# A change to a kernel

A Trainium2 kernel in Tile. Each change is traced through the code before it is run; then its result is given, and at the end why.

## The inputs

From the reference program:

~~~python
D_MODEL = 1024
BATCH = 1
SEQ = 512
DEPTH = 2
CHUNK = 64
Q_BLOCK = 128
MEM_LEN = 256
N_MIXERS = 2
ROPE_THETA = 500000.0
LN_EPS = 1e-5
DEEPNORM_ALPHA = (2.0 * DEPTH) ** 0.25
DEEPNORM_BETA = (8.0 * DEPTH) ** -0.25
DIFF_HEADS = 8
DIFF_HEAD_DIM = 64
DIFF_ROPE_DIM = DIFF_HEAD_DIM // 4
MLA_HEADS = 8
MLA_Q_RANK = 256
MLA_KV_RANK = 256
MLA_ROPE_DIM = 32
MLA_NOPE_DIM = 96
MLA_V_DIM = 128
IDX_HEADS = 16
IDX_DIM = 64
IDX_ROPE_DIM = IDX_DIM // 4
IDX_TOPK_MAX = 256
MEM_HEADS = 4
MEM_HEAD_DIM = D_MODEL // MEM_HEADS
N_GROUPS = 4
EXPERTS_PER_GROUP = 4
N_EXPERTS = N_GROUPS * EXPERTS_PER_GROUP
EXPERT_TOP_K = 2
EXPERT_FF = 512
N_DIFF_LAYERS = (DEPTH + 1) // 2
N_DSA_LAYERS = DEPTH // 2
kernel_name = "hybrid_diff_dsa_hmoe_deepnorm_encoder"
~~~

The reference program's inputs, by name, type and shape:

~~~text
x: float32 [1, 512, 1024]
mem: float32 [1, 256, 1024]
positions: int32 [1, 512]
a_w_in: float32 [1, 1024, 3072]
a_lambda: float32 [1, 4, 64]
a_subln_g: float32 [1, 128]
a_w_out: float32 [1, 1024, 1024]
b_w_in: float32 [1, 1024, 624]
b_q_norm_g: float32 [1, 256]
b_kv_norm_g: float32 [1, 256]
b_w_uq: float32 [1, 256, 1024]
b_w_qidx: float32 [1, 256, 1024]
b_w_uk: float32 [1, 8, 256, 96]
b_w_uv: float32 [1, 8, 256, 128]
b_w_out: float32 [1, 1024, 1024]
mem_w_kv: float32 [1024, 2048]
xa_w_q: float32 [2, 1024, 1024]
xa_w_out: float32 [2, 1024, 1024]
moe_w_group: float32 [2, 1024, 4]
moe_b_group: float32 [2, 4]
moe_w_expert: float32 [2, 1024, 16]
moe_b_expert: float32 [2, 16]
moe_w_gate: float32 [2, 16, 1024, 512]
moe_w_up: float32 [2, 16, 1024, 512]
moe_w_down: float32 [2, 16, 512, 1024]
ln_g: float32 [2, 3, 1024]
ln_b: float32 [2, 3, 1024]
~~~

## The kernel

This version passes the check below. Parts that the changes do not touch are left out, as marked.

~~~python
import math
import re
from contextlib import ExitStack
import numpy as np
import concourse.bass as bass
import concourse.tile as tile
from concourse import mybir
from concourse._compat import with_exitstack
from concourse.masks import make_identity
F32 = mybir.dt.float32
F32R = mybir.dt.float32r
F16 = mybir.dt.float16
BF16 = mybir.dt.bfloat16
I32 = mybir.dt.int32
AF = mybir.ActivationFunctionType
ALU = mybir.AluOpType
AX = mybir.AxisListType
ENG = mybir.EngineType
P = 128
D = 1024
KD = D // P
S = 512
NT = S // P
MEM = 256
FF = 512
NE = 16
CHUNK = 64
EPS = 1e-5
ALPHA = (2.0 * 2) ** 0.25
NEG = -1.0e30
TOPK = 128
CAP = 128
NONE = 600
BIG = 4096.0
NX = 6
S0 = 2
DBL = (5, 11)
HP = 400
FILL = [["q2"], ["v1", "q3"], ["q4"], ["v2", "q5"], ["m0", "q6"], ["v3", "q7"], ["m1", "m2"], ["m3"]]
NFIRST = 3
NSEC = 4
SCH = 1
PREST = 2
EX = 7
DSA = ("P0 P1 F0 P2 F1 q0 P3 F2 q1 F3 s0 s1 q2 s2 q3 s3 u0 u1 u2 u3 "
       "k0 k1 k2 k3 k4 k5 k6 k7 v0 v1 v2 v3 x1 a0 x2 a1 x3 a2 a3")
LNS = 768
WB = 6
RB = 3
MDEP = 6
TWO_PI = 2.0 * math.pi
C1 = 6.28125
C2 = float(np.float32(np.round((TWO_PI - C1) * 2.0 ** 19) / 2.0 ** 19))
C3 = float(np.float32(TWO_PI - C1 - C2))
RMAGIC = 1.5 * 2.0 ** 23
PI_IN = 3.1415925
IF_ENG = [ENG.PE, ENG.DVE, ENG.Activation, ENG.Pool, ENG.SP]
@with_exitstack
def encoder(ctx: ExitStack, tc: tile.TileContext, I, out, taps=None):
    nc = tc.nc
    taps = taps or {}
    const = ctx.enter_context(tc.tile_pool(name="const", bufs=1))
    sb = ctx.enter_context(tc.tile_pool(name="sb", bufs=2))
    ps = ctx.enter_context(tc.tile_pool(name="ps", bufs=2, space=bass.MemoryType.PSUM))
    dr = ctx.enter_context(tc.tile_pool(name="dr", bufs=1, space=bass.MemoryType.DRAM))
    def mm(name):
        return ps.tile([P, 512], F32, tag="mm", name=name, bufs=2)
    def tp(name):
        return ps.tile([P, 512], F32, tag="tp", name=name, bufs=2)
    def sc2(name):
        return ps.tile([P, 1024], F32, tag="sc", name=name, bufs=2)
    BUFS = dict(a=3, b=2, c=2, d=2, e=2, f=2, g=2)
    def t4(tag, name, shape=None, dtype=F32):
        return sb.tile(shape or [P, 1024], dtype, tag=tag, name=name, bufs=BUFS[tag])
    def t2(tag, name, shape=None, dtype=F32):
        return sb.tile(shape or [P, 512], dtype, tag=tag, name=name, bufs=BUFS[tag])
    def act8(name, shape, dtype=F32R):
        return sb.tile(shape, dtype, tag="act", name=name, bufs=8)
    def w8(name, shape, dtype=F32R):
        return sb.tile(shape, dtype, tag="W", name=name, bufs=WB)
    def r8(name, shape):
        return sb.tile(shape, F32, tag="R", name=name, bufs=RB)
    class Tall:
        def __init__(self, name, dtype=F32R):
            self.t = [act8(f"{name}{q}", [P, 4, S], dtype) for q in range(2)]
        def __call__(self, k, c=slice(0, S)):
            return self.t[k // 4][:, k % 4, c]
    def small(name, shape, dtype=F32, bufs=2):
        return sb.tile(shape, dtype, tag="_" + re.sub(r"\d+", "", name), name=name, bufs=bufs)
    def tap(name, t_ap):
        if name in taps:
            nc.sync.dma_start(taps[name], t_ap)
    ctx.enter_context(tc.manual_schedule(engines={ENG.SP, ENG.Pool}))
    ident = const.tile([P, P], F32, name="ident")
    make_identity(nc, ident)
    junk = const.tile([P, 1024], BF16, name="junk")
    iota = sb.tile([P, P], F32, tag="e", name="iotaw", bufs=BUFS["e"])
    nc.gpsimd.iota(iota, pattern=[[1, P]], base=0, channel_multiplier=0, allow_small_or_imprecise_dtypes=True)
    iota16 = const.tile([P, P], F16, name="iota16")
    nc.vector.tensor_copy(iota16, iota)
    pidx = const.tile([P, 1], F32, name="pidx")
    nc.gpsimd.iota(pidx, pattern=[[0, 1]], base=0, channel_multiplier=1, allow_small_or_imprecise_dtypes=True)
    tokm = const.tile([P, NT], F16, name="tokm")
    tokf = const.tile([P, NT], F32, name="tokf")
# ... lines 105 to 107 left out
    iotab = const.tile([P, P], F32, name="iotab")
    nc.vector.tensor_scalar(iotab, iota, BIG, None, op0=ALU.add)
    tri = const.tile([P, P], BF16, name="tri")
    nc.vector.tensor_scalar(tri, iota, pidx, None, op0=ALU.is_gt)
    iota_w = iota
    iota = const.tile([P, NE], F32, name="iota")
    nc.vector.tensor_copy(iota, iota_w[:, 0:NE])
    ones_b = const.tile([P, P], BF16, name="ones_b")
    nc.vector.memset(ones_b, 1.0)
    mrow = const.tile([1, P], BF16, name="mrow")
    nc.vector.memset(mrow[:, 0:CHUNK], NEG)
    nc.vector.memset(mrow[:, CHUNK:P], 0.0)
    mcol = const.tile([1, P], BF16, name="mcol")
    nc.vector.memset(mcol[:, 0:CHUNK], 0.0)
    nc.vector.memset(mcol[:, CHUNK:P], 1.0)
    posi = const.tile([P, NT], I32, name="posi")
    nc.gpsimd.dma_start(posi, I["positions"].rearrange("o (t p) -> p (o t)", p=P))
    CS = const.tile([P, NT, 32], F32, name="CS")
    SN = const.tile([P, NT, 32], F32, name="SN")
    CSD = const.tile([P, NT, 16], F32, name="CSD")
    SND = const.tile([P, NT, 16], F32, name="SND")
    def rope_tables():
        fr = const.tile([P, 16], F32, name="fr")
        freqs = (np.float64(500000.0) ** (-np.arange(16, dtype=np.float64) / 16.0)).astype(np.float32)
        for i in range(16):
            nc.gpsimd.memset(fr[:, i:i + 1], float(freqs[i]))
        posf = const.tile([P, NT], F32, name="posf")
        nc.vector.tensor_copy(posf, posi)
# ... lines 136 to 146 left out
        nc.vector.tensor_scalar(cang, ang, -1.0, None, op0=ALU.mult)
        nc.vector.tensor_tensor(cang, cang, ang, op=ALU.min)
        nc.vector.tensor_scalar(cang, cang, math.pi / 2, None, op0=ALU.add)
        nc.scalar.activation(SN[:, :, 16:32], ang, AF.Sin)
        nc.scalar.activation(CS[:, :, 0:16], cang, AF.Sin)
        nc.vector.tensor_copy(CS[:, :, 16:32], CS[:, :, 0:16])
        nc.vector.tensor_scalar(SN[:, :, 0:16], SN[:, :, 16:32], -1.0, None, op0=ALU.mult)
        nc.vector.tensor_copy(CSD, CS.rearrange("p t (n s) -> p t n s", s=2)[:, :, :, 0])
        nc.vector.tensor_copy(SND, SN.rearrange("p t (n s) -> p t n s", s=2)[:, :, :, 0])
    last_rsqrt = [None]
    def rsqrt(v, n, name):
        y = small("rsy" + name, [P, n])
        w = small("rsw" + name, [P, n])
        yi = small("rsi" + name, [P, n], I32)
        nc.vector.tensor_scalar(yi, v.bitcast(I32), 1, None, op0=ALU.logical_shift_right)
        nc.vector.tensor_scalar(y.bitcast(I32), yi, -1, 0x5F3759DF, op0=ALU.mult, op1=ALU.add)
        for _ in range(3):
            nc.vector.tensor_tensor(w, y, y, op=ALU.mult)
            nc.vector.scalar_tensor_tensor(w, w, -0.5, v, op0=ALU.mult, op1=ALU.mult)
            last_rsqrt[0] = nc.vector.scalar_tensor_tensor(y, w, 1.5, y, op0=ALU.add, op1=ALU.mult)
        return y
    def wsplit(raw, hi, lo, scale=None, chunks=1, eng=nc.vector):
        if scale is None:
            n = raw.shape[1] // chunks
            for c in (slice(j * n, j * n + n) for j in range(chunks)):
                nc.scalar.activation(hi[:, c], raw[:, c], AF.Copy)
                eng.tensor_tensor(lo[:, c], raw[:, c], hi[:, c].bitcast(F32), op=ALU.subtract)
        else:
            for k in range(raw.shape[1]):
                nc.scalar.activation(hi[:, k], raw[:, k], AF.Copy, scale=scale(k))
                nc.vector.scalar_tensor_tensor(lo[:, k], raw[:, k], scale(k), hi[:, k].bitcast(F32),
                                               op0=ALU.mult, op1=ALU.subtract)
        return hi, lo
    class Stream:
        def __init__(self):
            self.units, self.raw, self.n = [], {}, 0
        def add(self, name, src, shape=(P, 8, 256), scale=None, alloc=w8, depth=RB):
            loads = src if callable(src) else (lambda raw: [(raw, src)])
            self.units.append((name, loads, list(shape), scale, alloc, depth))
        def ahead(self, depth, q=nc.sync):
            for m in range(self.n, min(self.n + depth, len(self.units))):
                if m not in self.raw:
                    nm, loads, shape, _, alloc, _ = self.units[m]
                    self.raw[m] = r8(f"{nm}r", shape)
                    for sl, src in loads(self.raw[m]):
                        q.dma_start(sl, src)
        def get(self, name, chunks=1, eng=nc.vector):
            n = self.n
            nm, _, shape, scale, alloc, depth = self.units[n]
            assert nm == name, (nm, name)
            self.ahead(1)
            W = wsplit(self.raw[n], alloc(name + "h", shape), alloc(name + "l", shape), scale, chunks, eng)
            self.n += 1
            self.ahead(depth)
            return W
    U = Stream()
    def ts(t):
        return slice(t * P, (t + 1) * P)
    def mm3(o, terms):
        n = len(terms)
        for i, (lh, ll, rh, rl) in enumerate(terms):
            nc.tensor.matmul(o, lh, rh, start=i == 0, stop=False)
            nc.tensor.matmul(o, lh, rl, start=False, stop=False)
            nc.tensor.matmul(o, ll, rh, start=False, stop=i == n - 1)
    def split_evac(hi, lo, src):
        nc.scalar.activation(hi, src, AF.Copy)
        nc.vector.tensor_sub(lo, src, hi.bitcast(F32))
    def to_T(src, hT, t, name):
        pt = sc2(name)
        for k in range(8):
            nc.tensor.transpose(pt[:, k * P:(k + 1) * P], src[:, k * P:(k + 1) * P], ident)
        v = pt.rearrange("p (k n) -> p k n", k=8)
        c = slice(t * P, (t + 1) * P)
        for q in range(2):
            vq = v[:, 4 * q:4 * q + 4]
            if len(hT) == 2:
                split_evac(hT[0].t[q][:, :, c], hT[1].t[q][:, :, c], vq)
            elif q == 0:
                nc.scalar.activation(hT[0].t[q][:, :, c], vq, AF.Copy)
            else:
                nc.vector.tensor_copy(hT[0].t[q][:, :, c], vq)
    def rope(dst, src, cs, sn, n, half, name):
        c = cs.unsqueeze(1).to_broadcast([P, n, 2 * half])
        t1 = small("rpa", [P, n, 2 * half], bufs=1)
        t2 = small("rpb", [P, n, 2 * half], bufs=1)
        nc.vector.tensor_tensor(t1, src, c, op=ALU.mult)
        nc.vector.tensor_tensor(t2[:, :, 0:half], src[:, :, half:],
                                sn[:, 0:half].unsqueeze(1).to_broadcast([P, n, half]), op=ALU.mult)
        nc.vector.tensor_tensor(t2[:, :, half:], src[:, :, 0:half],
                                sn[:, half:].unsqueeze(1).to_broadcast([P, n, half]), op=ALU.mult)
        nc.vector.tensor_tensor(dst, t1, t2, op=ALU.add)
    gb_cache = {}
    def load_gb(i, j, q=nc.gpsimd):
        g = t4("a", f"g{i}{j}")
        q.dma_start(g, I["ln_g"][i, j].partition_broadcast(P))
        b = t4("a", f"b{i}{j}")
        q.dma_start(b, I["ln_b"][i, j].partition_broadcast(P))
        return g, b
    last_sq = [None]
    def ln_stats(hx, sums, name, eps=EPS):
        nmu = small(name + "m", [P, 1])
        if len(sums) == 2:
            nc.vector.tensor_scalar(nmu, sums[0], sums[1], -1.0 / D, op0=ALU.add, op1=ALU.mult)
        else:
            nc.vector.tensor_scalar(nmu, sums[0], -1.0 / D, None, op0=ALU.mult)
        ss = small(name + "s", [P, 1])
        last_sq[0] = nc.scalar.activation(junk, hx, AF.Square, bias=nmu, accum_out=ss)
        v = small(name + "v", [P, 1])
        nc.vector.tensor_scalar(v, ss, 1.0 / D, eps, op0=ALU.mult, op1=ALU.add)
        return nmu, rsqrt(v, 1, name)
    def ln_scale(hx, nmu, gb):
        nc.vector.scalar_tensor_tensor(hx, hx, nmu, gb[0], op0=ALU.add, op1=ALU.mult)
    def ln_shift(hx, rstd, gb):
        c = slice(0, LNS)
        last = nc.vector.scalar_tensor_tensor(hx[:, c], hx[:, c], rstd, gb[1][:, c], op0=ALU.mult, op1=ALU.add)
        if LNS < D:
            c = slice(LNS, D)
            nc.gpsimd.tensor_scalar(hx[:, c], hx[:, c], rstd, None, op0=ALU.mult)
            nc.gpsimd.tensor_tensor(hx[:, c], hx[:, c], gb[1][:, c], op=ALU.add)
        return last
    def wq4(ap, q):
        return ap[:, q * 256:(q + 1) * 256].rearrange("(k p) n -> p k n", p=P)
    def out_proj(oT, src, ij, name, after, R=None, pre=None):
        sums = [[small(f"{name}s{t}{hf}", [P, 1], bufs=2 * NT) for hf in range(2)] for t in range(NT)]
        gb = load_gb(*ij)
        hx = reload(src, f"{name}x")
        for hf in range(2):
            W = [U.get(f"{name}w{hf}{q}") for q in range(2)]
            for t in range(NT):
                o = mm(f"{name}o{hf}{t}")
                for q in range(2):
                    mm3(o[:, q * 256:(q + 1) * 256],
                        [(oT[0](k, ts(t)), oT[1](k, ts(t)),
                          W[q][0][:, k, :], W[q][1][:, k, :]) for k in range(8)])
                c = slice(hf * 512, hf * 512 + 512)
                nc.vector.scalar_tensor_tensor(hx[t][:, c], hx[t][:, c], ALPHA, o, op0=ALU.mult, op1=ALU.add,
                                               accum_out=sums[t][hf])
                if R:
                    router_part(R, t, hf, hx[t][:, c], f"{name}{t}{hf}")
                if hf == 1:
                    stats = ln_stats(hx[t], sums[t], f"{name}ln{t}")
                    if R:
                        router_logits(R, t, stats)
                    ln_scale(hx[t], stats[0], gb)
                    ln_shift(hx[t], stats[1], gb)
                    after(t, hx[t])
                    if pre:
                        pre(t)
    def reload(src, name, tags="abcd", q=nc.gpsimd, t0=0):
        hx = []
        for t, tag in enumerate(tags, t0):
            x = t4(tag, f"{name}{t}")
            q.dma_start(x, src[ts(t), :])
            hx.append(x)
        return hx
    def diff_attention(x_ap):
        w_in = I["a_w_in"][0]
        hT = (Tall("xTh"), Tall("xTl"))
        for t in range(NT):
            xt = t4("abcd"[t], f"x{t}")
            nc.sync.dma_start(xt, x_ap[t * P:(t + 1) * P, :])
            if t == 1:
                U.ahead(1)
            to_T(xt, hT, t, f"xT{t}")
        W0 = U.get("wqk0", chunks=4)
        rope_tables()
        lamt = t2("e", "lamt", [P, 4, 64])
        nc.gpsimd.dma_start(lamt, I["a_lambda"][0].rearrange("a d -> (a d)").partition_broadcast(P))
        lp = t2("f", "lp", [P, 2, 64])
        lv = lamt.rearrange("p (a b) d -> p a b d", b=2)
# ... lines 317 to 320 left out
        nlam = const.tile([P, 1], F32, name="nlam")
# ... lines 322 to 328 left out
        def qk_proj(h):
            W = U.get(f"wqk{h}") if h else W0
# ... lines 331 to 363 left out
        def v_proj(g):
            W = U.get(f"wv{g}")
            vs[g] = t4("b", f"V{g}", [P, NT, 256])
            for th in range(2):
                pv = mm(f"pv{g}{th}")
                for u in range(2):
                    c = ts(2 * th + u)
                    mm3(pv[:, u * 256:(u + 1) * 256],
                        [(hT[0](k, c), hT[1](k, c), W[0][:, k, :], W[1][:, k, :]) for k in range(8)])
                nc.any.tensor_copy(vs[g][:, 2 * th:2 * th + 2, :], pv.rearrange("p (u n) -> p u n", u=2))
        def attend(h):
            V = vs[h // 2][:, :, ts(h % 2)]
            Q, K = qkT[h][:, 0], qkT[h][:, 1]
            og = t2("g", f"og{h}", [P, NT, P])
            ssq = small(f"ssq{h}", [P, NT])
            for t in range(NT):
                n = (t + 1) * P
                c = ts(t)
                nm = f"{h}{t}"
                sc = sc2(f"sc{nm}").rearrange("p (c n) -> p c n", c=2)
                for cc in range(2):
                    r = slice(64 * cc, 64 * cc + 64)
                    nc.tensor.matmul(sc[:, cc, 0:n], Q[r, c], K[r, 0:n], start=True, stop=False)
                    nc.tensor.matmul(sc[:, cc, c], mrow, mcol, start=False, stop=True)
                mx = small(f"mx{nm}", [P, 2])
                nc.vector.tensor_reduce(mx, sc[:, :, 0:n], axis=AX.X, op=ALU.max)
# ... lines 390 to 392 left out
                for cc in range(2):
                    nc.scalar.activation(p_[:, cc, 0:n], sc[:, cc, 0:n], AF.Exp, bias=mx[:, cc:cc + 1],
                                         scale=0.125, accum_out=sm[:, cc:cc + 1])
                rs = small(f"rs{nm}", [P, 2])
                nc.vector.reciprocal(rs, sm)
# ... lines 398 to 403 left out
                    nc.tensor.transpose(pt[:, ts(kt)], p_[:, 0, ts(kt)], ident)
                pT = t2("f", f"pTs{nm}")
                nc.any.tensor_copy(pT[:, 0:n], pt[:, 0:n])
                po = tp(f"po{nm}")
                for kt in range(t + 1):
                    nc.tensor.matmul(po[:, 0:P], pT[:, ts(kt)], V[:, kt, :], start=kt == 0, stop=kt == t)
                nc.scalar.activation(og[:, t, :], po[:, 0:P], AF.Copy, scale=rs[:, 0:1])
                nc.scalar.activation(junk[:, 0:P], po[:, 0:P], AF.Square, scale=rs[:, 0:1],
                                     accum_out=ssq[:, t:t + 1])
            nc.vector.tensor_scalar(ssq, ssq, 1.0 / P, EPS, op0=ALU.mult, op1=ALU.add)
            rstd = rsqrt(ssq, NT, f"rms{h}")
            nc.vector.tensor_tensor(og, og, rstd.unsqueeze(2).to_broadcast([P, NT, P]), op=ALU.mult)
            pt = tp(f"oT{h}")
            for t in range(NT):
                nc.tensor.transpose(pt[:, ts(t)], og[:, t, :], ident)
            split_evac(oT[0](h), oT[1](h), pt)
        qk_proj(0)
        v_proj(0)
        qk_proj(1)
        for h in range(8):
            attend(h)
            for f in FILL[h]:
                if f[0] == "m":
                    mem_kv(int(f[1]))
                else:
                    (qk_proj if f[0] == "q" else v_proj)(int(f[1]))
        return oT
    mk_d = dr.tile([4, P, 2, MEM], F32, name="mk_d")
    mv_d = dr.tile([4, P, 2, MEM], F32, name="mv_d")
    memT = []
    def mem_T():
        mh = w8("memTh", [P, 8, MEM])
        ml = w8("memTl", [P, 8, MEM])
        for u in range(2):
            mt = t4("d", f"mem{u}")
            nc.sync.dma_start(mt, I["mem"][0, u * P:(u + 1) * P, :])
            pt = sc2(f"mT{u}")
            for k in range(8):
                nc.tensor.transpose(pt[:, k * P:(k + 1) * P], mt[:, k * P:(k + 1) * P], ident)
            v = pt.rearrange("p (k n) -> p k n", k=8)
            split_evac(mh[:, :, ts(u)], ml[:, :, ts(u)], v)
        memT.extend([mh, ml])
    def mem_kv(h):
        if not memT:
            mem_T()
        mh, ml = memT
        W = U.get(f"mwk{h}")
        o = mm(f"mk{h}")
        for dt in range(2):
            mm3(o[:, dt * MEM:(dt + 1) * MEM],
                [(W[0][:, k, dt * P:(dt + 1) * P], W[1][:, k, dt * P:(dt + 1) * P],
                  mh[:, k, :], ml[:, k, :]) for k in range(8)])
        st = t4("d", f"mks{h}", [P, 512])
        nc.any.tensor_copy(st, o)
        nc.gpsimd.dma_start(mk_d[h], st.rearrange("p (a n) -> p a n", a=2))
        W = U.get(f"mwv{h}")
        o = mm(f"mv{h}")
        for u in range(2):
            mm3(o[:, u * 256:(u + 1) * 256],
                [(mh[:, k, ts(u)], ml[:, k, ts(u)],
                  W[0][:, k, :], W[1][:, k, :]) for k in range(8)])
# ... lines 465 to 467 left out
    def mem_attention(i, hT):
        oT = (Tall(f"xoTh{i}"), Tall(f"xoTl{i}"))
        Qs = {}
        def q_proj(h):
            nm = f"{i}{h}"
            W = U.get(f"xwq{nm}")
            Q = Qs[h] = t4("a", f"xQ{nm}", [P, 2, S])
            o = [mm(f"xq{nm}{dt}") for dt in range(2)]
            for hf in range(2):
                c = slice(hf * 256, hf * 256 + 256)
                for dt in range(2):
                    mm3(o[dt][:, c], [(W[0][:, k, ts(dt)], W[1][:, k, ts(dt)], hT[0](k, c), hT[1](k, c))
                                      for k in range(8)])
            for dt in range(2):
                nc.any.tensor_copy(Q[:, dt, :], o[dt])
        def attend(h):
            nm = f"{i}{h}"
            Q = Qs[h]
# ... lines 486 to 524 left out
    h_d = dr.tile([S, D], F32, name="h_d")
    acc_d = dr.tile([S, D], F32, name="acc_d")
# ... lines 527 to 543 left out
        pc = tp(f"pc{i}")
# ... lines 545 to 565 left out
    def router_logits(R, t, stats):
        lg, rc = R["lg"][:, t, :], R["c"]
        nc.vector.scalar_tensor_tensor(lg, rc[:, 0:20], stats[0], lg, op0=ALU.mult, op1=ALU.add)
        nc.vector.tensor_tensor(lg, lg, R["lp"][:, 0:20], op=ALU.add)
        nc.vector.scalar_tensor_tensor(lg, lg, stats[1], rc[:, 20:40], op0=ALU.mult, op1=ALU.add)
    def router(i, R):
        lg = R["lg"]
        V = nc.vector
        n_ = [0]
        def T(shape, dtype=F32):
            n_[0] += 1
            if shape[1:] == [NT, NE] and dtype == F32:
                return sb.tile(shape, dtype, tag="rt", name=f"rt{i}_{n_[0]}", bufs=12)
            return sb.tile(shape, dtype, tag=f"rt{n_[0]}", name=f"rt{i}_{n_[0]}", bufs=1)
        def bc(x, n):
            return x.unsqueeze(2).to_broadcast([P, NT, n])
        def first(val, mx, n):
            m = T([P, NT, n])
            V.tensor_tensor(m, val, bc(mx, n), op=ALU.is_lt)
            V.scalar_tensor_tensor(m, m, 1000.0, iota[:, 0:n].unsqueeze(1).to_broadcast([P, NT, n]),
                                   op0=ALU.mult, op1=ALU.add)
            ix = T([P, NT])
            V.tensor_reduce(ix, m, axis=AX.X, op=ALU.min)
            oh = T([P, NT, n])
            V.tensor_tensor(oh, iota[:, 0:n].unsqueeze(1).to_broadcast([P, NT, n]), bc(ix, n), op=ALU.is_equal)
            return ix, oh
# ... lines 592 to 596 left out
        _, gsel = first(g, gm, 4)
# ... lines 598 to 610 left out
        sel = T([P, NT, 16])
        V.tensor_tensor(sel, oh1, oh2, op=ALU.add)
# ... lines 613 to 623 left out
        V.scalar_tensor_tensor(posm, pre, BIG, sel, op0=ALU.add, op1=ALU.mult)
# ... lines 625 to 709 left out
    def expert_units(i, e):
        def w(nm):
            a = I["moe_w_" + nm][i]
            return a[e] if isinstance(e, int) else a[bass.ds(e, 1)].rearrange("o a b -> (o a) b")
        us = []
        for q in range(2):
            for nm in ("gate", "up"):
                us.append((w(nm)[:, q * 256:(q + 1) * 256].rearrange("(k p) f -> p k f", p=P), [P, 8, 256]))
        for q in range(2):
            us.append((w("down")[q * 256:(q + 1) * 256, :].rearrange("(k p) f -> p k f", p=P), [P, 2, 1024]))
        return us
    last_ix = [None]
    def slot_tokens(pos, nm):
        o = tp(f"pi{nm}")
        for t in range(NT):
            oh = sb.tile([P, P], F16, tag="oh", name=f"oh{nm}{t}", bufs=2)
            nc.vector.tensor_scalar(oh, iota16, pos[:, t:t + 1], None, op0=ALU.is_equal)
            nc.tensor.matmul(o[:, 0:1], oh, tokm[:, t:t + 1], start=t == 0, stop=t == NT - 1)
        idx = small(f"ix{nm}", [P, 1], I32)
        last_ix[0] = nc.vector.tensor_scalar(idx, o[:, 0:1], float(NONE), None, op0=ALU.add)
        return idx
    def slots(who, cv, e, base, nm, dt=I32):
# ... lines 732 to 738 left out
        for t in range(NT):
            oh = sb.tile([P, P], F32, tag="ohf", name=f"oh{nm}{t}", bufs=2)
# ... lines 741 to 750 left out
    def gather_begin(nm):
        x = t4("a", f"xg{nm}")
        nc.gpsimd.memset(x, 0.0)
        return x
    def gather(idx, x):
        nc.gpsimd.indirect_dma_start(out=x, out_offset=None, in_=h_d[:, :],
                                     in_offset=bass.IndirectOffsetOnAxis(ap=idx[:, 0:1], axis=0),
                                     bounds_check=S - 1, oob_is_err=False)
    def gathered_T(x, nm, both=None):
        if both is None:
            xh = t4("b", f"xh{nm}", [P, 8, P], F32R)
            xl = t4("c", f"xl{nm}", [P, 8, P], F32R)
        else:
            xh, xl = both
        pt = sc2(f"xgT{nm}")
        for k in range(8):
            nc.tensor.transpose(pt[:, ts(k)], x[:, ts(k)], ident)
        split_evac(xh, xl, pt.rearrange("p (k n) -> p k n", k=8))
        return xh, xl
    def ff_half(q, xT, W, nm):
        xh, xl = xT
        pg = mm(f"pg{nm}{q}")
        pu = mm(f"pu{nm}{q}")
        for j, o in enumerate((pg, pu)):
            U = W(2 * q + j)
            mm3(o[:, 0:256], [(xh[:, k, :], xl[:, k, :], U[0][:, k, :], U[1][:, k, :]) for k in range(8)])
        hid = t2("f", f"hid{nm}{q}", [P, 256])
        with tc.high_priority(offset=HP):
            nc.scalar.activation(hid, pg[:, 0:256], AF.Silu)
            nc.vector.tensor_tensor(hid, hid, pu[:, 0:256], op=ALU.mult)
        return hid
    def hid_T(q, hid, nm):
        pt = tp(f"hT{nm}{q}")
        for f in range(2):
            nc.tensor.transpose(pt[:, ts(f)], hid[:, ts(f)], ident)
        hs = t2("e", f"hs{nm}{q}", [P, 2, 256], F32R)
        with tc.high_priority(offset=HP):
            split_evac(hs[:, 0], hs[:, 1], pt[:, 0:256])
        return hs
    def put_back(y, py, ix, sw):
        nc.scalar.activation(y[:, 0:512], py[:, 0:512], AF.Copy, scale=sw)
        nc.vector.tensor_scalar(y[:, 512:1024], py[:, 512:1024], sw, None, op0=ALU.mult)
        nc.gpsimd.indirect_dma_start(out=acc_d[:, :], out_offset=bass.IndirectOffsetOnAxis(ap=ix[:, 0:1], axis=0),
                                     in_=y, in_offset=None, bounds_check=S - 1, oob_is_err=False,
                                     compute_op=ALU.add)
    def ff_down(hT, W, ix, sw, nm):
        py = sc2(f"py{nm}")
        D_ = [W(4), W(5)]
        for n in range(2):
            c = slice(n * 512, (n + 1) * 512)
            mm3(py[:, c], [(hT[f // 2][:, 0, ts(f % 2)], hT[f // 2][:, 1, ts(f % 2)],
                            D_[f // 2][0][:, f % 2, c], D_[f // 2][1][:, f % 2, c]) for f in range(4)])
        put_back(t4("d", f"y{nm}"), py, ix, sw)
    def down_part(q, py, hs, Dq):
        for f in range(2):
            for n in range(2):
                c = slice(n * 512, (n + 1) * 512)
                for k, (a, b) in enumerate(((0, 0), (0, 1), (1, 0))):
                    nc.tensor.matmul(py[:, c], hs[:, a, ts(f)], Dq[b][:, f, c], start=q == f == k == 0,
                                     stop=q == f == 1 and k == 2)
    PERM, XU = {}, {}
    def moe(i, R, before, after, first):
        rt = router(i, R)
        xg, xT = {}, {}
        blocks = {p: ([p, NE + DBL.index(p)] if p in DBL else [p]) for p in range(NE)}
        for v in range(2):
            xg[v] = gather_begin(f"{i}_{v}")
        posm = next(rt)
        SX = {}
        def place(v):
            p = v if v < NE else DBL[v - NE]
            SX[v] = slots(who, cv, prm[:, p:p + 1], None if v < NE else float(CAP), f"{i}_{v}")
        def fetch(p):
            for v in blocks.get(p, []):
                if v not in xg:
                    xg[v] = gather_begin(f"{i}_{v}")
                if v < S0:
                    ix = slot_tokens(posm[:, :, v], f"{i}_{v}")
                else:
                    place(v)
                    ix = SX[v][0]
                gather(ix, xg[v])
        def turn(p):
            for v in blocks.get(p, []):
                xT[v] = gathered_T(xg.pop(v), f"{i}_{v}")
        def block(j):
            nm = f"{i}_x{j}"
            ix, sw, _ = slots(who, cv, xtra["e"][:, j:j + 1], xtra["b"][:, j:j + 1], nm)
            nc.gpsimd.memset(XG, 0.0)
            gather(ix, XG)
            gathered_T(XG, nm, XT)
# ... lines 842 to 844 left out
            def W(q):
                if q not in unit:
                    src, shape = us[q]
                    view = [t.rearrange("p (a b) -> p a b", a=shape[1]) for t in [XR[q % 2]] + X[q % 3]]
                    nc.sync.dma_start(view[0], src)
                    wsplit(*view)
                    unit[q] = view[1:]
                return unit[q]
# ... lines 853 to 855 left out
        def extra(j):
            with tc.If(nx > j):
                block(j)
                if j + 1 < NX:
                    extra(j + 1)
        def last_select():
            sel = t2("g", f"bsel{i}", [P, S], F32R)
            ix = small(f"lx{i}", [P, 1])
            nc.vector.tensor_copy(ix, SX[NE - 1][0])
            for t in range(NT):
                nc.vector.tensor_scalar(sel[:, ts(t)], iota16, float(t * P), ix, op0=ALU.add, op1=ALU.is_equal)
            return sel, SX[NE - 1][2]
# ... lines 868 to 874 left out
        for p in range(NE):
# ... lines 876 to 878 left out
            def W(j):
                if j not in unit:
                    if p == 0 and j < len(first):
                        unit[j] = first[j]
                    elif p < S0:
                        with tc.issue_after(ix0):
                            unit[j] = U.get(f"mw{i}_{p}_{j}")
                    else:
                        unit[j] = U.get(f"mw{i}_{p}_{j}")
                return unit[j]
            h = [ff_half(0, xT[v], W, n) for v, n in zip(bl, nm)]
# ... lines 890 to 897 left out
            if p + 3 == NE:
                sel, wsel = last_select()
            if len(bl) == 1:
                h1 = ff_half(1, xT.pop(p), W, nm[0])
                hT = [hid_T(0, h[0], nm[0])]
                turn(p + 1)
                hT.append(hid_T(1, h1, nm[0]))
                if p + 1 < NE:
                    ff_down(hT, W, *SX[p][:2], nm[0])
            else:
                h1, hT = [], []
                for k, v in enumerate(bl):
                    hT.append(hid_T(0, h[k], nm[k]))
                    h1.append(ff_half(1, xT.pop(v), W, nm[k]))
                    if k == 0:
                        turn(p + 1)
                py = [sc2(f"py{n}") for n in nm]
                for k in range(2):
                    down_part(0, py[k], hT[k], W(4))
                    hT[k] = hid_T(1, h1[k], nm[k])
                for k, v in enumerate(bl):
                    down_part(1, py[k], hT[k], W(5))
                    put_back(t4("d", f"y{nm[k]}"), py[k], *SX[v][:2])
            if p == EX:
                XR = [act8(f"XR{i}{q}", [P, 2048], F32) for q in range(2)]
                X = [[(act8, w8)[k](f"X{i}{q}{k}", [P, 2048]) for k in range(2)] for q in range(3)]
                XG = gather_begin(f"{i}_x")
                XT = (t4("b", f"Xh{i}", [P, 8, P], F32R), t4("c", f"Xl{i}", [P, 8, P], F32R))
                nx = nc.values_load(xtra["n"][0:1, 0:1], engines=IF_ENG, min_val=0, max_val=NX)
                extra(0)
        nm = nm[0]
        W(4), W(5)
        hx = reload(acc_d, f"mhx{i}", "aaab")
        gb = (t4("c", f"mg{i}"), t4("b", f"mb{i}"))
        for j in range(2):
            nc.sync.dma_start(gb[j], I[("ln_g", "ln_b")[j]][i, 2].partition_broadcast(P))
        py = sc2(f"py{nm}")
        yh, yl = (t4("d", f"by{v}{i}", [P, D], F32R) for v in "hl")
        for n in range(2):
            c = slice(n * 512, (n + 1) * 512)
            mm3(py[:, c], [(hT[f // 2][:, 0, ts(f % 2)], hT[f // 2][:, 1, ts(f % 2)],
                            W(4 + f // 2)[0][:, f % 2, c], W(4 + f // 2)[1][:, f % 2, c]) for f in range(4)])
            with tc.high_priority(offset=HP):
                split_evac(yh[:, c], yl[:, c], py[:, c])
        sums = small(f"ms{i}", [P, NT])
        nmu = small(f"mn{i}", [P, NT])
        ss = small(f"mq{i}", [P, NT])
        for t in range(NT):
            pc = sc2(f"pc{nm}{t}")
            for n in range(2):
                c = slice(n * 512, (n + 1) * 512)
                nc.tensor.matmul(pc[:, c], sel[:, ts(t)], yh[:, c], start=True, stop=False)
                nc.tensor.matmul(pc[:, c], sel[:, ts(t)], yl[:, c], start=False, stop=True)
            nc.vector.scalar_tensor_tensor(hx[t], pc, wsel[:, t, 1:2], hx[t], op0=ALU.mult, op1=ALU.add,
                                           accum_out=sums[:, t:t + 1])
            nc.vector.tensor_scalar(nmu[:, t:t + 1], sums[:, t:t + 1], -1.0 / D, None, op0=ALU.mult)
            nc.scalar.activation(junk, hx[t], AF.Square, bias=nmu[:, t:t + 1], accum_out=ss[:, t:t + 1])
            ln_scale(hx[t], nmu[:, t:t + 1], gb)
        before()
        nc.vector.tensor_scalar(ss, ss, 1.0 / D, EPS / ALPHA ** 2, op0=ALU.mult, op1=ALU.add)
        rstd = rsqrt(ss, NT, f"mln{i}")
        for t in range(NT):
            last = ln_shift(hx[t], rstd[:, t:t + 1], gb)
            after(t, hx[t])
        return last
    def dsa(hT, W3):
        Wq, Wkv, Wr = W3
        cT = [act8(f"cT{x}", [P, 4, S]) for x in "hl"]
        krT = t2("f", "krT", [64, S], F32R)
        kiT = [t2("g", "kiTa", [P, S]), t2("f", "kiTb", [P, S])]
        for u in range(2):
            nc.gpsimd.memset(kiT[u][64 * (1 - u):64 * (1 - u) + 64, :], 0.0)
        widx = const.tile([P, NT, 16], F32, name="widx")
        pbs = {}
        def compress_mm(t):
            c = ts(t)
            pb = pbs[t] = sc2(f"bp{t}")
            p1, p2 = pb[:, 0:512], pb[:, 512:624]
            for j, W in enumerate((Wq, Wkv)):
                mm3(p1[:, j * 256:(j + 1) * 256],
                    [(hT[0](k, c), hT[1](k, c), W[0][:, k, :], W[1][:, k, :]) for k in range(8)])
            mm3(p2, [(hT[0](k, c), hT[1](k, c), Wr[0][:, k, :], Wr[1][:, k, :]) for k in range(8)])
        def compress(t):
            c = ts(t)
            pb = pbs.pop(t)
            p1, p2 = pb[:, 0:512], pb[:, 512:624]
            ss = small(f"bss{t}", [P, 2])
            for j in range(2):
                nc.scalar.activation(junk[:, 0:256], p1[:, j * 256:(j + 1) * 256], AF.Square, accum_out=ss[:, j:j + 1])
            nc.vector.tensor_scalar(ss, ss, 1.0 / 256, EPS, op0=ALU.mult, op1=ALU.add)
            rstd = rsqrt(ss, 2, f"brs{t}")
            cn = t2("e", f"bcn{t}", [P, 512])
            for j in range(2):
                nc.scalar.activation(cn[:, j * 256:(j + 1) * 256], p1[:, j * 256:(j + 1) * 256], AF.Copy,
                                     scale=rstd[:, j:j + 1])
            nc.scalar.activation(widx[:, t, :], p2[:, 96:112], AF.Copy, scale=1.0 / 32)
            kk = small(f"bkk{t}", [P, 192], bufs=1)
            rope(kk[:, 0:32].unsqueeze(1), p2[:, 0:32].unsqueeze(1), CS[:, t], SN[:, t], 1, 16, f"brk{t}")
            nc.scalar.activation(kk[:, 80:128], p2[:, 48:96], AF.Copy)
            rope(kk[:, 64:80].unsqueeze(1), p2[:, 32:48].unsqueeze(1), CSD[:, t], SND[:, t], 1, 8, f"bri{t}")
# ... lines 998 to 1010 left out
        def qproj(W, t, n, half, cs, sn, dst, name):
            c = ts(t)
            pq = sc2(f"{name}p{t}")
            for hf in range(2):
                hs = slice(hf * 512, hf * 512 + 512)
                mm3(pq[:, hs], [(cT[0][:, k, c], cT[1][:, k, c], W[0][:, k, hs], W[1][:, k, hs])
                                for k in range(2)])
            d = D // n
# ... lines 1019 to 1023 left out
            for u in range(2):
# ... lines 1025 to 1028 left out
                if u:
                    nc.vector.tensor_copy(dst.t[u][:, :, c], v)
                else:
                    nc.scalar.activation(dst.t[u][:, :, c], v, AF.Copy)
        qiT = Tall("qiT", F32)
        qT = Tall("bqT", F32)
        W2 = {}
        def qi(t):
            if "qi" not in W2:
                W2["qi"] = U.get("bwqi")
            qproj(W2["qi"], t, 16, 8, CSD, SND, qiT, "qi")
        def uq(t):
            if "uq" not in W2:
                W2["uq"] = U.get("bwuq")
            qproj(W2["uq"], t, 8, 16, CS, SN, qT, "uq")
# ... lines 1044 to 1072 left out
        def uk(h):
            if "uk" not in W2:
                W2["uk"] = U.get("bwuk")
            Wuk = W2["uk"]
            o = mm(f"bk{h}")
            nc.tensor.matmul(o, emb, krT, start=True, stop=False)
            for k in range(2):
                for a, b in ((0, 0), (0, 1), (1, 0)):
                    nc.tensor.matmul(o, Wuk[a][:, k, h, :], cT[b][:, 2 + k, :], start=False,
                                     stop=k == 1 and a == 1)
            nc.scalar.activation(kT(h), o, AF.Copy)
        V = []
# ... lines 1085 to 1099 left out
        def topk(t):
            m = masks[t]
            for r in range(TOPK // 8):
                m8 = small(f"m8{t}{r}", [P, 8], bufs=4)
                nc.vector.max(m8, m)
                nc.vector.match_replace(out=m, in_to_replace=m8, in_values=m, imm_value=3.0e8 * NEG)
            nc.vector.tensor_scalar(m, m, 3.0e8 * NEG, NEG, op0=ALU.not_equal, op1=ALU.mult)
# ... lines 1107 to 1153 left out
    gsub = const.tile([P, 1], F32, name="gsub")
    gq = const.tile([P, 2], F32, name="gq")
    gkv = const.tile([P, 2], F32, name="gkv")
    def plan():
        def k256(ap, c):
            return ap[:, c:c + 256].rearrange("(k p) n -> p k n", p=P)
        def k2(ap):
            return ap.rearrange("(k p) n -> p k n", p=P)
        w_in = I["a_w_in"][0]
        def qk(h):
            def loads(raw):
                return [(raw[:, :, ts(j)],
                         w_in[:, j * D + h * P:j * D + (h + 1) * P].rearrange("(k p) n -> p k n", p=P))
                        for j in range(2)]
            U.add(f"wqk{h}", loads)
        def v(g):
            U.add(f"wv{g}", k256(w_in, 2 * D + g * 256))
        def m(h):
            U.add(f"mwk{h}", k256(I["mem_w_kv"], h * 256))
            U.add(f"mwv{h}", k256(I["mem_w_kv"], D + h * 256))
        for f in ["q0", "v0", "q1"] + sum(FILL, []):
            dict(q=qk, v=v, m=m)[f[0]](int(f[1]))
        def proj(name, ap, scale=None):
            for hf in range(2):
                for q in range(2):
                    U.add(f"{name}w{hf}{q}", k256(ap, hf * 512 + q * 256), scale=scale)
        def bq(k):
            return gq[:, k:k + 1]
        def bkv(k):
            return gkv[:, k:k + 1]
        def heads(ap, w):
            def loads(raw):
                if w < P:
                    nc.gpsimd.memset(raw[:, :, :, 0:P - w], 0.0)
                return [(raw[:, k, :, P - w:], ap[:, ts(k), :].rearrange("h p n -> p h n")) for k in range(2)]
            return loads
        for i in range(2):
            if i == 0:
                proj("op0", I["a_w_out"][0], lambda k: gsub)
            else:
                w_b = I["b_w_in"][0]
                U.add("bwq", k256(w_b, 0))
                U.add("bwkv", k256(w_b, 256))
                U.add("bwr", w_b[:, 512:624].rearrange("(k p) n -> p k n", p=P), (P, 8, 112),
                      alloc=lambda name, shape: t4("d", name, shape, F32R))
                U.add("bwqi", k2(I["b_w_qidx"][0]), (P, 2, D), bq)
# ... lines 1200 to 1206 left out
            for n in range(6 * NE):
                p, j = divmod(n, 6)
                def loads(raw, i=i, p=p, j=j):
                    if (i, p) not in XU:
                        e = p
                        if p >= S0:
                            e = nc.values_load(PERM[i][0:1, p:p + 1], engines=[ENG.SP], min_val=0, max_val=NE - 1)
                        XU[i, p] = expert_units(i, e)
                    return [(raw, XU[i, p][j][0])]
                U.add(f"mw{i}_{p}_{j}", loads, (P, 8, 256) if j < 4 else (P, 2, 1024),
                      alloc=(act8, w8)[n % 7 % 2], depth=min(RB, (6 * S0 if n < 6 else 6 * NE) - n - 1))
    plan()
    nc.gpsimd.dma_start(gsub, I["a_subln_g"].rearrange("o d -> d o"))
    nc.gpsimd.dma_start(gq, I["b_q_norm_g"].rearrange("o (k p) -> p (o k)", p=P))
    nc.gpsimd.dma_start(gkv, I["b_kv_norm_g"].rearrange("o (k p) -> p (o k)", p=P))
    x_ap = I["x"][0]
    h2_d = dr.tile([S, D], F32, name="h2_d")
    oT = diff_attention(x_ap)
    nl = 2
    for i in range(nl):
        hT = (Tall(f"hTh{i}"), Tall(f"hTl{i}"))
        def after0(t, h):
            tap(f"ln{i}0_{t}", h)
            nc.gpsimd.dma_start(h_d[ts(t), :], h)
            to_T(h, hT, t, f"hT{i}{t}")
        if i == 0:
            out_proj(oT, x_ap, (i, 0), f"op{i}", after0)
        else:
            out_proj(oT, h2_d, (i, 0), f"op{i}", after0)
        oT = mem_attention(i, hT)
        R = router_begin(i)
        def after1(t, h):
            tap(f"ln{i}1_{t}", h)
            nc.gpsimd.dma_start(h_d[ts(t), :], h)
            nc.sync.dma_start(acc_d[ts(t), :], h)
        first = []
        def pre(t):
            if t < NFIRST:
                first.append(U.get(f"mw{i}_0_{t}"))
        out_proj(oT, h_d, (i, 1), f"xp{i}", after1, R, pre)
        gT = []
        def before():
            if i + 1 < nl:
                U.ahead(RB, nc.gpsimd)
                gT.extend([Tall("gTh"), Tall("gTl")])
        def after2(t, h):
            tap(f"ln{i}2_{t}", h)
            if i + 1 == nl:
                nc.sync.dma_start(out[0, ts(t), :], h)
            else:
                nc.sync.dma_start(h2_d[ts(t), :], h)
                to_T(h, gT, t, f"gT{i}{t}")
        end = moe(i, R, before, after2, first)
        if i + 1 < nl:
            with tc.issue_after(end.ins):
                W3 = [U.get(n, eng=e) for n, e in (("bwq", nc.vector), ("bwkv", nc.gpsimd), ("bwr", nc.gpsimd))]
            oT = dsa(gT, W3)
_INS = ["x", "mem", "positions", "a_w_in", "a_lambda", "a_subln_g", "a_w_out",
        "b_w_in", "b_q_norm_g", "b_kv_norm_g", "b_w_uq", "b_w_qidx", "b_w_uk", "b_w_uv", "b_w_out",
        "mem_w_kv", "xa_w_q", "xa_w_out",
        "moe_w_group", "moe_b_group", "moe_w_expert", "moe_b_expert", "moe_w_gate", "moe_w_up", "moe_w_down",
        "ln_g", "ln_b"]
_OUTS = [((1, 512, 1024), "float32")]
def kernel(**inputs):
    import concourse.bacc as _bacc
    from concourse.bass_utils import run_bass_kernel_spmd as _run
    nc = _bacc.Bacc("TRN2", target_bir_lowering=False, num_devices=1)
    arrays, aps = {}, {}
    for name in _INS:
        a = np.ascontiguousarray(inputs[name])
        arrays[f"in_{name}_dram"] = a
        aps[name] = nc.dram_tensor(f"in_{name}_dram", a.shape, mybir.dt.from_np(a.dtype), kind="ExternalInput").ap()
    outs = [nc.dram_tensor(f"out_{i}_dram", shape, mybir.dt.from_np(np.dtype(d)), kind="ExternalOutput").ap()
            for i, (shape, d) in enumerate(_OUTS)]
    with tile.TileContext(nc, schedule_with_timeline_sim=True) as tc:
        encoder(tc, aps, outs[0])
    r = _run(nc, [arrays], core_ids=[0])
    return r.results[0]["out_0_dram"]
~~~

## The check

Each version is built for the chip and then run in the instruction-level simulator with its race detector on. The run must end, and the outputs must be finite and agree with the reference within bounds. A version can fail by a data race, a semaphore race, a deadlock, NaN or inf, wrong values, a read of memory that it has not written, or a refusal by the build. The simulator fills memory that was never written with NaN and refuses most reads of bytes that still belong to an earlier tile. Tile gives a tile its slot at its first write; tiles of one tag take their slots in the order in which the code first writes them, while other ready work may be reordered; a deadlock over slots is found when the kernel is built.

## Change 1, to the kernel above

~~~diff
--- before.py
+++ after.py
@@ -45,6 +45,8 @@
 DSA = ("P0 P1 F0 P2 F1 q0 P3 F2 q1 F3 s0 s1 q2 s2 q3 s3 u0 u1 u2 u3 "
        "k0 k1 k2 k3 k4 k5 k6 k7 v0 v1 v2 v3 x1 a0 x2 a1 x3 a2 a3")
 LNS = 768
+TG = 2
+TLNS = 1024
 WB = 6
 RB = 3
 MDEP = 6
@@ -153,17 +155,22 @@
         nc.vector.tensor_scalar(SN[:, :, 0:16], SN[:, :, 16:32], -1.0, None, op0=ALU.mult)
         nc.vector.tensor_copy(CSD, CS.rearrange("p t (n s) -> p t n s", s=2)[:, :, :, 0])
         nc.vector.tensor_copy(SND, SN.rearrange("p t (n s) -> p t n s", s=2)[:, :, :, 0])
-    last_rsqrt = [None]
-    def rsqrt(v, n, name):
+    def rsqrt(x, n, name, mul, add):
+        v = small("rsv" + name, [P, n])
         y = small("rsy" + name, [P, n])
         w = small("rsw" + name, [P, n])
         yi = small("rsi" + name, [P, n], I32)
+        k = 2.0 ** 26
+        nc.vector.tensor_scalar(v, x, mul * k, add * k, op0=ALU.mult, op1=ALU.add)
         nc.vector.tensor_scalar(yi, v.bitcast(I32), 1, None, op0=ALU.logical_shift_right)
-        nc.vector.tensor_scalar(y.bitcast(I32), yi, -1, 0x5F3759DF, op0=ALU.mult, op1=ALU.add)
-        for _ in range(3):
-            nc.vector.tensor_tensor(w, y, y, op=ALU.mult)
-            nc.vector.scalar_tensor_tensor(w, w, -0.5, v, op0=ALU.mult, op1=ALU.mult)
-            last_rsqrt[0] = nc.vector.scalar_tensor_tensor(y, w, 1.5, y, op0=ALU.add, op1=ALU.mult)
+        nc.vector.tensor_scalar(y.bitcast(I32), yi, -1, 0x5F3759DF - 2 ** 31, op0=ALU.mult, op1=ALU.add)
+        for c in (3.0, 12.0, 768.0):
+            if n == 1:
+                nc.vector.scalar_tensor_tensor(w, y, v, y, op0=ALU.mult, op1=ALU.mult)
+            else:
+                nc.vector.tensor_tensor(w, y, y, op=ALU.mult)
+                nc.vector.tensor_tensor(w, w, v, op=ALU.mult)
+            nc.vector.scalar_tensor_tensor(y, w, -c, y, op0=ALU.add, op1=ALU.mult)
         return y
     def wsplit(raw, hi, lo, scale=None, chunks=1, eng=nc.vector):
         if scale is None:
@@ -251,16 +258,14 @@
             nc.vector.tensor_scalar(nmu, sums[0], -1.0 / D, None, op0=ALU.mult)
         ss = small(name + "s", [P, 1])
         last_sq[0] = nc.scalar.activation(junk, hx, AF.Square, bias=nmu, accum_out=ss)
-        v = small(name + "v", [P, 1])
-        nc.vector.tensor_scalar(v, ss, 1.0 / D, eps, op0=ALU.mult, op1=ALU.add)
-        return nmu, rsqrt(v, 1, name)
+        return nmu, rsqrt(ss, 1, name, 1.0 / D, eps)
     def ln_scale(hx, nmu, gb):
         nc.vector.scalar_tensor_tensor(hx, hx, nmu, gb[0], op0=ALU.add, op1=ALU.mult)
-    def ln_shift(hx, rstd, gb):
-        c = slice(0, LNS)
+    def ln_shift(hx, rstd, gb, n=LNS):
+        c = slice(0, n)
         last = nc.vector.scalar_tensor_tensor(hx[:, c], hx[:, c], rstd, gb[1][:, c], op0=ALU.mult, op1=ALU.add)
-        if LNS < D:
-            c = slice(LNS, D)
+        if n < D:
+            c = slice(n, D)
             nc.gpsimd.tensor_scalar(hx[:, c], hx[:, c], rstd, None, op0=ALU.mult)
             nc.gpsimd.tensor_tensor(hx[:, c], hx[:, c], gb[1][:, c], op=ALU.add)
         return last
@@ -410,8 +415,7 @@
                 nc.scalar.activation(og[:, t, :], po[:, 0:P], AF.Copy, scale=rs[:, 0:1])
                 nc.scalar.activation(junk[:, 0:P], po[:, 0:P], AF.Square, scale=rs[:, 0:1],
                                      accum_out=ssq[:, t:t + 1])
-            nc.vector.tensor_scalar(ssq, ssq, 1.0 / P, EPS, op0=ALU.mult, op1=ALU.add)
-            rstd = rsqrt(ssq, NT, f"rms{h}")
+            rstd = rsqrt(ssq, NT, f"rms{h}", 1.0 / P, EPS)
             nc.vector.tensor_tensor(og, og, rstd.unsqueeze(2).to_broadcast([P, NT, P]), op=ALU.mult)
             pt = tp(f"oT{h}")
             for t in range(NT):
@@ -801,9 +805,9 @@
             mm3(py[:, c], [(hT[f // 2][:, 0, ts(f % 2)], hT[f // 2][:, 1, ts(f % 2)],
                             D_[f // 2][0][:, f % 2, c], D_[f // 2][1][:, f % 2, c]) for f in range(4)])
         put_back(t4("d", f"y{nm}"), py, ix, sw)
-    def down_part(q, py, hs, Dq):
+    def down_part(q, py, hs, Dq, halves=(0, 1)):
         for f in range(2):
-            for n in range(2):
+            for n in halves:
                 c = slice(n * 512, (n + 1) * 512)
                 for k, (a, b) in enumerate(((0, 0), (0, 1), (1, 0))):
                     nc.tensor.matmul(py[:, c], hs[:, a, ts(f)], Dq[b][:, f, c], start=q == f == k == 0,
@@ -931,34 +935,35 @@
         gb = (t4("c", f"mg{i}"), t4("b", f"mb{i}"))
         for j in range(2):
             nc.sync.dma_start(gb[j], I[("ln_g", "ln_b")[j]][i, 2].partition_broadcast(P))
+        before()
         py = sc2(f"py{nm}")
         yh, yl = (t4("d", f"by{v}{i}", [P, D], F32R) for v in "hl")
+        down_part(0, py, hT[0], W(4))
         for n in range(2):
             c = slice(n * 512, (n + 1) * 512)
-            mm3(py[:, c], [(hT[f // 2][:, 0, ts(f % 2)], hT[f // 2][:, 1, ts(f % 2)],
-                            W(4 + f // 2)[0][:, f % 2, c], W(4 + f // 2)[1][:, f % 2, c]) for f in range(4)])
+            down_part(1, py, hT[1], W(5), (n,))
             with tc.high_priority(offset=HP):
                 split_evac(yh[:, c], yl[:, c], py[:, c])
-        sums = small(f"ms{i}", [P, NT])
-        nmu = small(f"mn{i}", [P, NT])
-        ss = small(f"mq{i}", [P, NT])
-        for t in range(NT):
-            pc = sc2(f"pc{nm}{t}")
-            for n in range(2):
-                c = slice(n * 512, (n + 1) * 512)
-                nc.tensor.matmul(pc[:, c], sel[:, ts(t)], yh[:, c], start=True, stop=False)
-                nc.tensor.matmul(pc[:, c], sel[:, ts(t)], yl[:, c], start=False, stop=True)
-            nc.vector.scalar_tensor_tensor(hx[t], pc, wsel[:, t, 1:2], hx[t], op0=ALU.mult, op1=ALU.add,
-                                           accum_out=sums[:, t:t + 1])
-            nc.vector.tensor_scalar(nmu[:, t:t + 1], sums[:, t:t + 1], -1.0 / D, None, op0=ALU.mult)
-            nc.scalar.activation(junk, hx[t], AF.Square, bias=nmu[:, t:t + 1], accum_out=ss[:, t:t + 1])
-            ln_scale(hx[t], nmu[:, t:t + 1], gb)
-        before()
-        nc.vector.tensor_scalar(ss, ss, 1.0 / D, EPS / ALPHA ** 2, op0=ALU.mult, op1=ALU.add)
-        rstd = rsqrt(ss, NT, f"mln{i}")
-        for t in range(NT):
-            last = ln_shift(hx[t], rstd[:, t:t + 1], gb)
-            after(t, hx[t])
+        for g in range(0, NT, TG):
+            sums = small(f"ms{i}{g}", [P, TG])
+            nmu = small(f"mn{i}{g}", [P, TG])
+            ss = small(f"mq{i}{g}", [P, TG])
+            for u in range(TG):
+                t = g + u
+                pc = sc2(f"pc{nm}{t}")
+                for n in range(2):
+                    c = slice(n * 512, (n + 1) * 512)
+                    nc.tensor.matmul(pc[:, c], sel[:, ts(t)], yh[:, c], start=True, stop=False)
+                    nc.tensor.matmul(pc[:, c], sel[:, ts(t)], yl[:, c], start=False, stop=True)
+                nc.vector.scalar_tensor_tensor(hx[t], pc, wsel[:, t, 1:2], hx[t], op0=ALU.mult, op1=ALU.add,
+                                               accum_out=sums[:, u:u + 1])
+                nc.vector.tensor_scalar(nmu[:, u:u + 1], sums[:, u:u + 1], -1.0 / D, None, op0=ALU.mult)
+                nc.scalar.activation(junk, hx[t], AF.Square, bias=nmu[:, u:u + 1], accum_out=ss[:, u:u + 1])
+                ln_scale(hx[t], nmu[:, u:u + 1], gb)
+            rstd = rsqrt(ss, TG, f"mln{i}{g}", 1.0 / D, EPS / ALPHA ** 2)
+            for u in range(TG):
+                last = ln_shift(hx[g + u], rstd[:, u:u + 1], gb, TLNS)
+                after(g + u, hx[g + u])
         return last
     def dsa(hT, W3):
         Wq, Wkv, Wr = W3
@@ -984,8 +989,7 @@
             ss = small(f"bss{t}", [P, 2])
             for j in range(2):
                 nc.scalar.activation(junk[:, 0:256], p1[:, j * 256:(j + 1) * 256], AF.Square, accum_out=ss[:, j:j + 1])
-            nc.vector.tensor_scalar(ss, ss, 1.0 / 256, EPS, op0=ALU.mult, op1=ALU.add)
-            rstd = rsqrt(ss, 2, f"brs{t}")
+            rstd = rsqrt(ss, 2, f"brs{t}", 1.0 / 256, EPS)
             cn = t2("e", f"bcn{t}", [P, 512])
             for j in range(2):
                 nc.scalar.activation(cn[:, j * 256:(j + 1) * 256], p1[:, j * 256:(j + 1) * 256], AF.Copy,
@@ -1244,11 +1248,12 @@
             if t < NFIRST:
                 first.append(U.get(f"mw{i}_0_{t}"))
         out_proj(oT, h_d, (i, 1), f"xp{i}", after1, R, pre)
-        gT = []
+        gT, W3 = [], []
         def before():
             if i + 1 < nl:
                 U.ahead(RB, nc.gpsimd)
                 gT.extend([Tall("gTh"), Tall("gTl")])
+                W3.extend(U.get(n, eng=nc.gpsimd) for n in ("bwq", "bwkv", "bwr"))
         def after2(t, h):
             tap(f"ln{i}2_{t}", h)
             if i + 1 == nl:
@@ -1258,8 +1263,6 @@
                 to_T(h, gT, t, f"gT{i}{t}")
         end = moe(i, R, before, after2, first)
         if i + 1 < nl:
-            with tc.issue_after(end.ins):
-                W3 = [U.get(n, eng=e) for n, e in (("bwq", nc.vector), ("bwkv", nc.gpsimd), ("bwr", nc.gpsimd))]
             oT = dsa(gT, W3)
 _INS = ["x", "mem", "positions", "a_w_in", "a_lambda", "a_subln_g", "a_w_out",
         "b_w_in", "b_q_norm_g", "b_kv_norm_g", "b_w_uq", "b_w_qidx", "b_w_uk", "b_w_uv", "b_w_out",
~~~

### Trace

1. Hunks in order.
- Constants `TG = 2`, `TLNS = 1024`.
- `rsqrt` takes `mul, add`, adds tile `rsv`, scales by 2^26, changes the magic constant and the Newton steps.
- `ln_stats`, `attend`, `compress`: the variance line moves into `rsqrt`. `ln_shift` gains `n`.
- `down_part` gains `halves`.
- `moe` tail: `before()` moves above `py`, `yh`, `yl`; `mm3` becomes `down_part` (PSUM tag "sc"); the final norm runs in groups of 2 with [P, 2] tiles.
- `before()` now calls `U.get` for bwq, bwkv (tag "W", 6 slots) and bwr (tag "d", 2 slots); the later `issue_after` block goes.

2. `rsqrt` arithmetic. Let V = v·2^26 and s = 1/sqrt(V). `0x5F3759DF - 2 ** 31` minus `yi` is the usual seed with the sign bit set, so y0 ≈ −s. The immediate is about −5.5e8 and the result lies within int32; rounding is of the same size as before.
- Step y ← (V·y² − c)·y. With y = a·s this gives a(a² − c).
- a = −1, c = 3: 2. a = 2, c = 12: −16. a = −16, c = 768: (−16)(256 − 768) = 8192 = 2^13.
- Each c is 3a², so the derivative 3a² − c vanishes: Newton convergence on all three steps.
- Result 2^13·s = 2^13 / (2^13·sqrt(v)) = 1/sqrt(v), positive. The values are right.

3. Operands of `rsqrt`. For n == 1, `v` is a [P,1] fp32 SBUF pointer scalar: (y·v)·y. For n > 1, two `tensor_tensor` ops. `v` is written by the first line before any read; all tiles start at partition 0. The old `mln` tiles were [P,4]; names `mln00`, `mln02` strip to one tag with 2 slots, one per group. No printed line uses `last_rsqrt`. Space growth is small, about 200 bytes per partition.

4. `down_part` flags on `py` (two banks). `down_part(0, ...)`: f=0, n=0, k=0 has start on bank 0; f=0, n=1, k=0 has start on bank 1. The Trainium skill, PSUM — Partial Sum Buffer, states that a first matmul clears the bits only in the bank holding its output, so the n=1 start leaves bank 0's group alone. `down_part(1, ..., (n,))` ends each half with stop at q=f=1, k=2. Terms (0,0), (0,1), (1,0) over `hs[:, a, ts(f)]` and `Dq[b][:, f, c]` match the old `mm3` with f//2 = q. The evacuation of bank 0 runs beside matmuls on bank 1, a different bank. Closed.

5. Grouped norm. g=0 covers t=0,1; g=2 covers t=2,3; columns u=0,1 of `sums`, `nmu`, `ss` are each written before `rsqrt` reads `ss`. `TLNS = 1024` gives slice(0,1024) and skips the GpSimd branch. `to_T` after group 0 takes "sc" tiles between `pc1` and `pc2`; each predecessor's readers precede it in the code.

6. Tag "d" in the tail of layer 0. `BUFS` gives `d=2`. bwr is added with `alloc=lambda name, shape: t4("d", name, shape, F32R)`, so `U.get("bwr")` allocates `bwrh` and `bwrl`, both tag "d", and `wsplit` writes them in that call. `yh, yl = (t4("d", f"by{v}{i}", ...) for v in "hl")` are also tag "d".
- Old order of first writes: yh, yl, then bwrh, bwrl after `moe` returned; yh and yl were released after the `pc` matmuls.
- New order: `before()` sits above `split_evac(yh..., yl...)`, so bwrh, bwrl are written first and hold both slots; yh, yl come third and fourth.

7. When does a "d" slot free up? yh needs bwrh or bwrl released, which follows their last reader. That reader is in `compress_mm`: `mm3(p2, [(hT[0](k, c), hT[1](k, c), Wr[0][:, k, :], Wr[1][:, k, :]) ...])`, where `mm3` reads both Wr[0] and Wr[1], and `hT` is `gT`.
- `gT` is written by `to_T(h, gT, t, ...)` in `after2`.
- `after2(t)` reads `hx[t]` after `ln_shift`, which follows `scalar_tensor_tensor(hx[t], pc, ...)`.
- `pc` comes from `matmul(pc[:, c], sel[:, ts(t)], yh[:, c], ...)`.
- So yh's first write waits on a slot, the slot waits on `compress_mm`, `compress_mm` waits on `gT`, and `gT` waits on yh. Can the scheduler write yh first? Tiles of one tag are first written in code order, so `high_priority` does not move yh ahead of bwrh and bwrl. The cycle holds on every schedule.

8. Is `U.get("bwq")` the right next unit at that point? `W(4), W(5)` above `before()` has consumed `mw0_15_5`, and the old code called the same three gets with no get in between, so the name assert holds. The condition `i + 1 < nl` is true for i = 0, so the cycle of step 7 is traced.

9. Tag "W" with 6 slots. Allocation is `(act8, w8)[n % 7 % 2]`: n=94 gives 94%7=3, so w8; n=95 gives 95%7=4, so act8. W(4) of the last expert holds 2 "W" slots, bwq and bwkv take 4: 6 in all, which fits once n=92 (92%7=1, w8) is released after `ff_half(1)`. Earlier "W" tiles have their readers before this point in the printed lines. No second cycle here.

10. Legality of `eng=nc.gpsimd` in `wsplit` for bwq: raw tile in "R", hi and lo in SBUF, no PSUM operand. The removed `issue_after(end.ins)` was an ordering hint; the data dependencies on raw tiles remain tracked. Units after bwr that `ahead(depth)` prefetches are in lines left out of `plan`; nothing rests on them.

11. Weighing. Steps 2 to 5 and 8 to 10 close. Step 7 is a cycle over the two "d" slots, certain, and a deadlock over slots is found when the kernel is built, before any value is computed. The forecast is a deadlock reported at build.

Verdict before the run: it deadlocks (chance of passing: 3 in 100).

### Result

The version deadlocked.

~~~text
DeadlockException: Deadlock detected!
Tile byh0_10908 (needed by I-10928, InstActivation from kernel.py::219) is waiting for a slot of tag 'd' of pool 'sb' (bufs=2); all of that tag's slots are held by bwrh_10899, bwrl_10900.
Tile bwuqh_11910 (needed by I-11912, InstActivation from kernel.py::183) is waiting for a slot of tag 'W' of pool 'sb' (bufs=6); all of that tag's slots are held by bwkvh_10893, bwkvl_10894, bwqh_10887, bwqih_11417, bwqil_11418, bwql_10888.
If the tiles on a line above must be live at the same time, raise bufs= for their tag or give some of them another tag.
  line 1284, in kernel: with tile.TileContext(nc, schedule_with_timeline_sim=True) as tc:
~~~

## Trying a fix

Steps 6 and 7 found this: `byh0_10908` waits for tag 'd' (bufs=2), held by `bwrh_10899` and `bwrl_10900`. The 'W' line follows, since `compress_mm` also reads bwq and bwkv. The repair must write `yh` and `yl` first, so `before()` moves below their evacuation.

~~~diff
--- before.py
+++ after.py
@@ -936,5 +936,4 @@
         for j in range(2):
             nc.sync.dma_start(gb[j], I[("ln_g", "ln_b")[j]][i, 2].partition_broadcast(P))
-        before()
         py = sc2(f"py{nm}")
         yh, yl = (t4("d", f"by{v}{i}", [P, D], F32R) for v in "hl")
@@ -945,4 +944,5 @@
             with tc.high_priority(offset=HP):
                 split_evac(yh[:, c], yl[:, c], py[:, c])
+        before()
         for g in range(0, NT, TG):
             sums = small(f"ms{i}{g}", [P, TG])
~~~

Now `bwrh` and `bwrl` wait only for the `pc` matmuls, which need neither them nor `compress_mm`. The moved call crosses no GpSimd or SP instruction. A prefetch after bwr may hold the SP queue until its raw tile is split, delaying the `h2_d` stores, but no `pc` matmul needs those. Tags "W" and "act" keep their order. What remains is a numeric or race fault that the deadlock hid, judged unlikely. Chance of passing: 88 in 100.

The patched version passed the check.

The run confirms that the patch cures the slot cycle, with no new fault in the simulator; it was not run on a chip. It gives up only the place of `before()` above `py`; the GpSimd gets stay ahead of the grouped norm. "must write `yh` and `yl` first" is too strong: another tag is untested. "wait only for the `pc` matmuls" holds for their slots; their writes also need the raw tile.

## Why change 1 failed

The deciding rule is the check's: tiles of one tag are first written in code order, and `BUFS` gives tag "d" two slots. A later tile of the tag that finds no slot free therefore needs a holder whose last reader does not depend on that tile. Here both holders, `bwrh` and `bwrl`, wait through `compress_mm` for `yh`.

Before the change these lines were protected because "bwr" was fetched after `moe` returned, when the code had already written `yh` and `yl` and issued the `pc` matmuls that free them.

On a chip. The build stops while the instructions are being ordered, so no program exists and nothing reaches a chip.

The trace in hindsight. Steps 6 and 7 decided it. The numbers hold on recount: 94%7=3, 95%7=4, 92%7=1, and 2, −16, 8192. One clause of step 10 is false: the first unit after bwr, `bwqi`, is printed in `plan`, and the units left out come after it. Step 9's "No second cycle here" covers the tail of `moe`; that the "W" line only followed from the first stall is borne out, since the patched version left tag "W" as it was and passed. Step 8 holds from printed lines: `bwq` is the first unit added after the last `mw0` unit. The patched version keeps the new `rsqrt`, `down_part` and grouped norm, so steps 2 to 5 meet no objection in the simulator.

To carry over. When an allocation is moved earlier, list the tiles of its tag in order of first write against `bufs`, including tags hidden in an `alloc` lambda. Then check, for each later tile that finds no slot free, that some slot holder has a last reader that does not depend on that tile.
